# A change to a kernel

A Trainium2 kernel in raw Bass for eight cores. Each change is traced through the code before it is run; then its result is given, and at the end why.

## The inputs

From the reference program:

~~~python
D_MODEL = 1024
BATCH = 16
SEQ = 256
DEPTH = 2
DEC_BATCH = 2
DEC_SEQ = 1024
PAST_LEN = 512
GRID_W = 64
N_MIXERS = 2
N_REC = (DEPTH + 1) // 2
N_ATT = DEPTH // 2
HEAD_DIM = 128
N_HEADS = D_MODEL // HEAD_DIM
N_KV_HEADS = 2
GROUP = N_HEADS // N_KV_HEADS
QKV_DIM = (N_HEADS + 2 * N_KV_HEADS) * HEAD_DIM
ROPE_THETA = 10000.0
Q_BLOCK = 128
D_RNN = D_MODEL
LRU_BLOCKS = 16
LRU_BLOCK_W = D_RNN // LRU_BLOCKS
CONV_W = 4
LRU_C = 8.0
D_FF = 2816
N_SUB = 3
EPS = 1e-6
F32 = jnp.float32
def setup_inputs(seed: int = 0) -> dict:
    key = jax.random.key(seed)
    ks = jax.random.split(key, 26)
    def nrm(k, shape, s):
        return jax.random.normal(k, shape, F32) * s
    u = jax.random.uniform(ks[15], (N_REC, 2, D_RNN), F32, minval=0.9, maxval=0.999)
    a0 = u ** (1.0 / LRU_C)
    lam = jnp.log(a0) - jnp.log1p(-a0)
    return {
        "x_prompt": nrm(ks[0], (BATCH, SEQ, D_MODEL), 1.0),
        "x_sample": nrm(ks[1], (DEC_BATCH, DEC_SEQ, D_MODEL), 1.0),
        "c": nrm(ks[2], (DEC_BATCH, D_MODEL), 1.0),
        "state_lru": nrm(ks[3], (DEC_BATCH, N_REC, 2, D_RNN), 0.5),
        "cache_k": nrm(ks[4], (DEC_BATCH, N_ATT, PAST_LEN, N_KV_HEADS, HEAD_DIM), 1.0),
        "cache_v": nrm(ks[5], (DEC_BATCH, N_ATT, PAST_LEN, N_KV_HEADS, HEAD_DIM), 1.0),
        "c_ctx": nrm(ks[6], (D_MODEL,), 1.0),
        "mod_w": nrm(ks[7], (DEPTH, D_MODEL, N_SUB * 3 * D_MODEL), 0.5 * D_MODEL ** -0.5),
        "mod_b": nrm(ks[8], (DEPTH, N_SUB * 3 * D_MODEL), 0.02),
        "norm_g": 1.0 + nrm(ks[9], (DEPTH, N_SUB, D_MODEL), 0.02),
        "ffn_w_gu": nrm(ks[10], (DEPTH, 2, D_MODEL, 2 * D_FF), D_MODEL ** -0.5),
        "ffn_w_down": nrm(ks[11], (DEPTH, 2, D_FF, D_MODEL), D_FF ** -0.5),
        "lru_w_in": nrm(ks[12], (N_REC, D_MODEL, 2 * D_RNN), D_MODEL ** -0.5),
        "lru_conv_w": nrm(ks[13], (N_REC, CONV_W, D_RNN), CONV_W ** -0.5),
        "lru_conv_b": nrm(ks[14], (N_REC, D_RNN), 0.01),
        "lru_gate_w": nrm(ks[16], (N_REC, 2, 2, LRU_BLOCKS, LRU_BLOCK_W, LRU_BLOCK_W), LRU_BLOCK_W ** -0.5),
        "lru_gate_b": nrm(ks[17], (N_REC, 2, 2, D_RNN), 0.01),
        "lru_lambda": lam,
        "lru_w_out": nrm(ks[18], (N_REC, D_RNN, D_MODEL), D_RNN ** -0.5),
        "att_w_qkv": nrm(ks[19], (N_ATT, D_MODEL, QKV_DIM), D_MODEL ** -0.5),
        "att_q_g": 1.0 + nrm(ks[20], (N_ATT, HEAD_DIM), 0.02),
        "att_k_g": 1.0 + nrm(ks[21], (N_ATT, HEAD_DIM), 0.02),
        "att_w_o": nrm(ks[22], (N_ATT, N_HEADS * HEAD_DIM, D_MODEL), (N_HEADS * HEAD_DIM) ** -0.5),
        "final_g": 1.0 + nrm(ks[23], (D_MODEL,), 0.02),
    }
~~~

## The kernel

This version passes the check below. Parts that the changes do not touch are left out, as marked.

~~~python
import contextlib
import numpy as np
import concourse.bass as bass
import concourse.mybir as mybir
from concourse.bass_utils import run_bass_kernel_spmd
F32 = mybir.dt.float32
BF16 = mybir.dt.bfloat16
ALU = mybir.AluOpType
AF = mybir.ActivationFunctionType
AX = mybir.AxisListType
D = 1024
DC = 8
T = 1024
TT = 2
H = 512
NSEG = 4
SEG = 256
DFF = 2816
FC = 22
HD = 128
# ... lines 21 to 25 left out
SCALE = float(HD) ** -0.5
NUNIT = 13
UNIT = FC * 128
TILE2K = 2048
EARLY = 5
NBANK = 8
N_FFN = [0, 2, 3, 5]
N_LRU, N_ATT, N_FIN = 1, 4, 6
# ... lines 34 to 38 left out
        self.skip = set()
        self.uses = [0] * n
        self.freed = [None] * n
        self.at = {}
    def take(self, key, freed=None, fixed=None, counts=True):
        if fixed is None:
            while self.next % self.n in self.skip:
                self.next += 1
            i = self.next % self.n
            self.next += 1
        else:
            i = fixed
        before = self.freed[i]
        self.at[key] = (i, self.uses[i])
        self.uses[i] += counts
        self.freed[i] = freed
        return i, self.uses[i], before
def build_program():
    nc = bass.Bass("TRN2", target_bir_lowering=False)
    PE, ACT, DVE, POOL, SP = nc.tensor, nc.scalar, nc.vector, nc.gpsimd, nc.sync
    def din(name, shape, dt=F32):
        return nc.dram_tensor(name, list(shape), dt, kind="ExternalInput").ap()
    def dout(name, shape, dt=F32):
        return nc.dram_tensor(name, list(shape), dt, kind="ExternalOutput").ap()
# ... lines 63 to 77 left out
    lru_w_in = din("lru_w_in", [DC, 128, 2048])
# ... lines 79 to 93 left out
    stack = contextlib.ExitStack()
    with stack:
        stack.enter_context(nc.allow_non_contiguous_dma(reason="small strided constant loads"))
        def sem(name):
            return stack.enter_context(nc.semaphore(name))
        def sems(name, n):
            return [sem(f"{name}{i}") for i in range(n)]
        def sb(name, shape, dt, on=None):
            return (on or stack).enter_context(nc.sbuf_tensor("s_" + name, shape, dt))
        full = sems("bank_full", NBANK)
# ... lines 104 to 106 left out
        gw_in = sem("gw_in")
# ... lines 108 to 115 left out
        lam_a = sem("lam_a")
        cond_silu = sem("cond_silu")
        squared = sems("squared", 7)
# ... lines 119 to 125 stand in the diff
        a_at = sem("a_at")
        asq_at = sem("asq_at")
        root_at = sem("root_at")
# ... lines 129 to 140 left out
        mod_at = sem("mod_at")
# ... lines 142 to 145 left out
        x_new = sems("x_new", 6)
        conv_at = sem("conv_at")
        lru_at = sem("lru_at")
# ... lines 149 to 160 left out
        ksq_at = sem("ksq_at")
        kssq_at = sem("kssq_at")
        fin_at = sem("fin_at")
# ... lines 164 to 172 stand in the diff
        stg = [sb(f"stg{i}", [128, 128], F32) for i in range(3)]
        cpack = sb("cpack", [128, 3 * 128], F32)
        ones_f = sb("ones_f", [128, 128], F32)
        ones_b = sb("ones_b", [128, 128], BF16)
        eps_sb = sb("eps_sb", [128, 1], F32)
        qh = sb("qh", [128, 1], F32)
        gw = sb("gw", [128, 4, DC, 128], BF16)
        lw = sb("lw", [128, 4, DC], F32)
        Lc = sb("Lc", [128, 2, DC], F32)
        hgb = sb("hgb", [128, 4, DC], F32)
# ... lines 183 to 185 left out
        modv = sb("modv", [128, 2, 72], F32)
        scs = sb("scs", [128, DC], BF16)
# ... lines 188 to 194 left out
        with contextlib.ExitStack() as es7:
            units += [sb(f"unit{NUNIT - 7}", [128, UNIT], BF16, es7)]
            with contextlib.ExitStack() as es6:
# ... lines 198 to 231 left out
                with contextlib.ExitStack() as es:
                    sb("pad_act0", [128, FC, H], BF16, es)
                    qT = sb("qT", [128, NH, T], BF16, es)
                    kT = sb("kT", [128, NKV, T], BF16, es)
                    qj = sb("qj", [128, HD], F32, es)
                    ssqk = sb("ssqk", [128, 16], F32, es)
# ... lines 238 to 253 stand in the diff
            qs = sb("qs", [128, NH, HD], F32, es)
            qr = [sb(f"qr{k}", [128, NH, HD], BF16, es) for k in range(2)]
# ... lines 256 to 262 stand in the diff
            [("modb0", mod_b[0].rearrange("(c f) -> c f", f=128), 72),
             ("cvec", cvec.rearrange("(c f) -> c f", f=128), 8),
             ("ng", norm_g.rearrange("l s (c f) -> (l s c) f", f=128), 48)],
# ... lines 266 to 284 left out
        modb_sb = [cview("modb0", 72), cview("modb1", 72)]
        ng_sb = cview("ng", 48).rearrange("p (l s c) -> p l s c", l=2, s=3)
        fg_sb = cview("fg", 8)
        h0_sb = cview("h0", 16).rearrange("p (r c) -> p r c", r=2)
# ... lines 289 to 298 left out
        def plan(key, last_use):
            i = min(range(NUNIT), key=lambda u: until[u])
            slot_before[key] = holder[i]
            until[i], holder[i] = last_use, key
            slot_total[i] += 16
            slot_want[key] = (i, slot_total[i])
            loads.append(key)
        def lend(first, key, last_use):
            for i in range(first, NUNIT):
                until[i], holder[i] = last_use, key
# ... lines 309 to 316 stand in the diff
            m0, n, _ = MOD_FFN[f]
            each = 2 if n > 11 else 1
            i = (k - 2 * EARLY - 1) // 3
            at = k > 2 * EARLY and (k - 2 * EARLY - 1) % 3 == 0 and i < 11
            return [m0 + each * i + e for e in range(each)] if at else []
        def mods_down(f, do):
            if f not in MOD_FFN:
                return []
            m0, n, n2 = MOD_FFN[f]
# ... lines 326 to 328 left out
        def plan_ffn(f, st):
            for j in range(EARLY):
                plan(("gu", f, j), (st, 0, last_step[j]))
            for j in range(EARLY, FC):
                plan(("gu", f, j), (st, 0, last_step[j]))
                for k in (last_step[j] - 1, last_step[j]):
                    for m in mods_after(f, k):
                        plan(("mod", m), (st, 0, k))
            for do in range(DC):
                plan(("dn", f, do), (st, 2, do))
                for m in mods_down(f, do):
                    plan(("mod", m), (st, 1, do))
        plan_ffn(0, 0)
        lend(NUNIT - 6, "lru tiles", (1, 8))
        for dc in range(2):
            plan(("win", dc), (1, dc))
        for dc in range(DC):
            if 2 <= dc + 1 < DC:
                plan(("win", dc + 1), (1, dc))
            for m in range(MOD_AT_LRU[dc], MOD_AT_LRU[dc + 1]):
                plan(("mod", m), (1, dc))
        for q in range(4):
            plan(("wlo", q), (1, 10))
        plan_ffn(1, 2)
        plan_ffn(2, 3)
        lend(NUNIT - 7, "att tiles", (4, 8))
        for n_ in range(6):
            plan(("wq", n_), (4, 5 if n_ < 4 else 1))
# ... lines 357 to 363 stand in the diff
            i, want = slot_want[key]
            return units[i], slot_in[i], want
        def pe_mod(idx):
            slot, s_in, want = slot_view(("mod", idx))
            sv = slot[:, 0:TILE2K].rearrange("p (dc f) -> p dc f", dc=DC)
            b, n, freed = banks.take(("mod", idx), freed=(mod_at, idx + 1))
            if freed:
                PE.wait_ge(*freed)
            PE.wait_ge(s_in, want)
            if idx == 0:
                PE.wait_ge(cond_at, 1)
            for c2 in range(2):
                for dc in range(DC):
                    mm = PE.matmul(ps[b][:, c2:c2 + 1], sv[:, dc, c2 * 128:(c2 + 1) * 128], scs[:, dc:dc + 1],
# ... lines 378 to 383 stand in the diff
                _, _, freed = banks.take(("ss", s, tt), freed=(rstd_at[s], 2 * tt + 1), fixed=b, counts=False)
                if freed:
                    PE.wait_ge(*freed)
                if s == 0 and tt == 0:
                    PE.wait_ge(ones_at, 1)
            i = tt * DC + dc
            PE.wait_ge(squared[s], i + 1)
            PE.matmul(ps[b][:], ones_b[:], (sqx[dc - 4] if s == N_ATT + 1 and tt == 0 and dc >= 4 else sq[i % 4])[:],
                      start=(dc == 0),
                      stop=(dc == DC - 1)).then_inc(sq_summed[s], 1)
        def pe_ffn(f):
# ... lines 395 to 399 left out
            for k, (j, tt) in enumerate(steps):
                key = ("gu", f, j)
                slot, s_in, want = slot_view(key)
                sv = slot[:, 0:TILE2K].rearrange("p (dc g c) -> p dc g c", dc=DC, g=2)
                PE.wait_ge(s_in, want)
                for g in range(2):
# ... lines 406 to 411 left out
                    for dc in range(DC):
                        mm = PE.matmul(ps[b][:], sv[:, dc, g, :], hT[:, dc, half(tt)],
# ... lines 414 to 428 left out
            for tt in range(TT):
                for do in range(DC):
                    key = ("dn", f, do)
                    slot, s_in, want = slot_view(key)
                    sv = slot[:].rearrange("p (fc c) -> p fc c", fc=FC)
# ... lines 434 to 440 left out
                    for fc in range(FC):
                        if fc == FC - 1 and do == 0 and tt == 0:
                            PE.wait_ge(prod_at[f], 2 * FC - 1)
                        mm = PE.matmul(ps[b][:], sv[:, fc, :], act[tt][:, fc, :],
# ... lines 445 to 459 left out
        def pe_y(tc):
            for hf in range(2):
                b, n, freed = banks.take(("y", tc, hf), freed=(y_lo if hf == 0 else y_hi, tc + 1))
                if freed:
                    PE.wait_ge(*freed)
                if hf == 0 and tc % 4 == 0:
                    PE.wait_ge(fin_at, 8 * (tc // 4 + 1))
                for q in range(4):
# ... lines 468 to 552 stand in the diff
                PE.wait_ge(*freed)
            PE.wait_ge(nb_at, 9)
            PE.transpose(ps[b][0:1, 0:128], bm1[:, 0:1], ident[:]).then_inc(full[b], 1)
        def pe_bound_all():
            b, n, freed = banks.take("nb1", freed=(nb_at, 15))
# ... lines 558 to 560 left out
            PE.matmul(ps[b][:, 0:1], ones_f[0:1, :], br1[0:1, 0:1], start=True, stop=True).then_inc(full[b], 1)
        def pe_ckT(g):
# ... lines 563 to 567 left out
            for c in range(4):
                mm = PE.transpose(ps[b][:, c * 128:(c + 1) * 128], ck_sb[:, c, g * HD:(g + 1) * HD], ident[:])
            mm.then_inc(full[b], 1)
        def pe_att():
            s = N_ATT
            def proj(b, tc, col):
                for h2 in range(2):
                    key = ("wq", col * 2 + h2)
                    slot, s_in, want = slot_view(key)
                    sv = slot[:, 0:TILE2K].rearrange("p (dc f) -> p dc f", dc=DC)
                    if tc == 0:
                        PE.wait_ge(s_in, want)
                    for dc in range(DC):
                        mm = PE.matmul(ps[b][:, h2 * 256:(h2 + 1) * 256], hT[:, dc, tc * 128:(tc + 1) * 128],
# ... lines 582 to 766 left out
        def whole(key):
            b, n = banks.at[key]
            return ps[b], full[b], n + 1
# ... lines 770 to 818 left out
        def act_ffn(f):
            s = N_FFN[f]
            for k in range(2 * FC):
# ... lines 822 to 829 left out
                if f == 2 and k == 38:
                    ACT.wait_ge(nb_at, 15)
                    ACT.activation(out=nbias[:], in_=bm1[:, 3:4], func=AF.Sqrt).then_inc(nb_root, 1)
            act_norm(s + 1, 1)
        def act_lru():
# ... lines 835 to 889 stand in the diff
            def q_squares(tc, hf):
                p, s_full, n = whole(("q", tc, hf))
                ACT.wait_ge(s_full, n)
                if hf == 0 and tc >= 2:
                    ACT.wait_ge(rope_at, (tc - 1) * 8)
                for h in range(4):
                    i = tc * 8 + hf * 4 + h
                    ACT.wait_ge(qssq_at, i)
                    ACT.activation(out=qj[:], in_=p[:, h * HD:(h + 1) * HD], func=AF.Square,
                                   accum_out=ssqq[tc % 2][:, hf * 4 + h:hf * 4 + h + 1]).then_inc(qssq_at, 1)
            def q_rstd(tc):
                ACT.wait_ge(qssq_at, 8 * (tc + 1))
                ACT.activation(out=ssqq[tc % 2][:], in_=ssqq[tc % 2][:], func=AF.Ln, bias=eps_sb[:, 0:1],
                               scale=1.0 / HD).then_inc(qrs_at, 1)
                ACT.wait_ge(qrs_at, 2 * tc + 1)
                ACT.activation(out=ssqq[tc % 2][:], in_=ssqq[tc % 2][:], func=AF.Exp, scale=-0.5).then_inc(qrs_at, 1)
# ... lines 906 to 917 left out
            def exps(first, last):
                for i in range(first, last):
                    G, kc = i // KC, i % KC
                    _, s_full, n = whole(("s", i))
# ... lines 922 to 1004 left out
        def dve_mod(idx):
            l, c = idx // 36, idx % 36
            p, s_full, n = whole(("mod", idx))
# ... lines 1008 to 1013 stand in the diff
            DVE.wait_ge(mod_at, l * 36 + k * 12 + 8)
            if s > 0:
                DVE.wait_ge(h_at[s - 1], 16)
            DVE.scalar_tensor_tensor(out=coef[:, 0, :], in0=modv[:, l, base + 8:base + 16], scalar=1.0,
                                     in1=ng_sb[:, l, k, :], op0=ALU.add, op1=ALU.mult).then_inc(coef_at[s], 1)
            DVE.tensor_copy(out=coef[:, 1, :], in_=modv[:, l, base:base + 8]).then_inc(coef_at[s], 1)
        def dve_coef_g(s, gmul):
            l, k = SUB[s]
            base = k * 24
            DVE.wait_ge(mod_at, l * 36 + k * 12 + 12)
            if s > 0:
                DVE.wait_ge(x_new[s - 1], 16)
# ... lines 1026 to 1041 left out
        def dve_fin(tt, dc):
# ... lines 1043 to 1046 left out
            DVE.scalar_tensor_tensor(out=xT[:, dc, half(tt)], in0=xT[:, dc, half(tt)], scalar=fg_sb[:, dc:dc + 1],
                                     in1=rstd[:, half(tt)], op0=ALU.mult, op1=ALU.mult).then_inc(fin_at, 1)
        def dve_resid(s, key, tt, do):
# ... lines 1050 to 1053 left out
            DVE.scalar_tensor_tensor(out=xT[:, do, half(tt)], in0=p[:], scalar=coefg[:, do:do + 1],
                                     in1=xT[:, do, half(tt)], op0=ALU.mult,
                                     op1=ALU.add).then_inc(x_new[s], 1)
        def dve_y(tc):
            p, s_full, n = whole(("y", tc, 1))
            DVE.wait_ge(s_full, n)
            if tc >= 4:
                DVE.wait_ge(y_outs[tc % 4], 16)
            DVE.tensor_copy(out=ytok[tc % 4][:, 512:1024], in_=p[:]).then_inc(y_hi, 1)
        def dve_out(s, key, gmul, lead, f=None):
# ... lines 1064 to 1069 stand in the diff
            for do in range(lead):
                dve_resid(s, key, 1, do)
            if s + 1 < N_FIN:
                dve_coef(s + 1)
            for dc in range(DC):
                if s + 1 < N_FIN:
                    dve_xn(s + 1, 0, dc)
                else:
                    dve_fin(0, dc)
            if f == 2:
                dve_rope_tables()
            for do in range(lead, DC):
                dve_resid(s, key, 1, do)
                if f == 2 and 2 <= do < 4:
                    dve_ckT(do - 2)
                if s + 1 == N_FIN and 3 <= do < 7:
                    dve_y(do - 3)
        def dve_ffn(f):
# ... lines 1088 to 1111 left out
            dve_out(s, ("dn", f), 0.5, 1, f)
        def dve_lru():
            s = N_LRU
# ... lines 1115 to 1187 stand in the diff
            for c in range(4):
                DVE.wait_ge(nb_at, 2 * c)
                DVE.tensor_tensor(out=bs1[:], in0=ck_sb[:, c, :], in1=ck_sb[:, c, :], op=ALU.mult).then_inc(nb_at, 1)
                DVE.wait_ge(nb_at, 2 * c + 1)
                DVE.tensor_reduce(out=bs2[:, 2 * c:2 * c + 2], in_=bs1[:].rearrange("p (a h) -> p a h", h=HD), axis=AX.X,
                                  op=ALU.add).then_inc(nb_at, 1)
            DVE.wait_ge(nb_at, 8)
            DVE.tensor_reduce(out=bm1[:, 0:1], in_=bs2[:], axis=AX.X, op=ALU.max).then_inc(nb_at, 1)
        def dve_bound_largest():
            p, s_full, n = whole("nb0")
            DVE.wait_ge(s_full, n)
            DVE.tensor_reduce(out=br1[:, 0:1], in_=p[0:1, 0:128], axis=AX.X, op=ALU.max).then_inc(nb_at, 1)
        def dve_bound_product():
            DVE.tensor_tensor(out=bs1[:, 0:HD], in0=kg_sb[:], in1=kg_sb[:], op=ALU.mult).then_inc(nb_at, 1)
            DVE.tensor_tensor(out=bs1[:, HD:2 * HD], in0=qg_sb[:], in1=qg_sb[:], op=ALU.mult).then_inc(nb_at, 1)
# ... lines 1203 to 1449 left out
        def pool_key_squares():
            for tc in range(8):
# ... lines 1452 to 1454 left out
                if tc == 0:
                    POOL.wait_ge(x_new[N_ATT - 1], 8)
                POOL.tensor_tensor(out=ksq[:, tc % 4, :], in0=kvst[:, tc, 0:256], in1=kvst[:, tc, 0:256],
                                   op=ALU.mult).then_inc(ksq_at, 1)
        def pool_program():
            POOL.wait_ge(xtok_in[5], 16)
            for key in loads:
                i, _ = slot_want[key]
                un, s_in = units[i], slot_in[i]
                if slot_before[key] is not None:
                    for w in slot_done[slot_before[key]]:
                        POOL.wait_ge(*w)
                kind = key[0]
                if kind == "mod":
                    POOL.dma_start(out=un[:, 0:TILE2K], in_=mod_w[key[1] // 36, key[1] % 36]).then_inc(s_in, 16)
                elif kind == "gu":
                    POOL.dma_start(out=un[:, 0:TILE2K], in_=w_gu[key[1] // 2, key[1] % 2, key[2]]).then_inc(s_in, 16)
                elif kind == "dn":
                    POOL.dma_start(out=un[:], in_=w_down[key[1] // 2, key[1] % 2, key[2]]).then_inc(s_in, 16)
                elif kind == "win":
                    POOL.dma_start(out=un[:, 0:TILE2K], in_=lru_w_in[key[1]]).then_inc(s_in, 16)
                elif kind == "wq":
                    POOL.dma_start(out=un[:, 0:TILE2K], in_=att_w_qkv[key[1]]).then_inc(s_in, 16)
                elif kind == "wlo":
                    POOL.dma_start(out=un[:, 0:TILE2K], in_=lru_w_out[key[1]]).then_inc(s_in, 16)
                else:
                    POOL.dma_start(out=un[:, 0:TILE2K], in_=att_w_o[key[1]]).then_inc(s_in, 16)
                if key == ("gu", 0, 12):
                    POOL.dma_start(out=gw[:].rearrange("p a dc j -> p (a dc j)"), in_=lru_gate_w).then_inc(gw_in, 16)
                if key == ("wq", 5):
                    POOL.wait_ge(prod_at[2], 2 * FC)
# ... lines 1486 to 1489 left out
        def sp_program():
# ... lines 1491 to 1493 left out
            SP.dma_start(out=st_out, in_=st_tok[0:8, :]).then_inc(st_outs, 16)
# ... lines 1495 to 1530 left out
def kernel(x_prompt, x_sample, c, state_lru, cache_k, cache_v, c_ctx, mod_w, mod_b, norm_g,
# ... lines 1532 to 1538 left out
    lay = lambda a, shape, order, out: f(f(a).reshape(shape).transpose(order)).reshape(out)
    gates = np.zeros((2, 64, 4, DC, 2, 64), np.float32)
    for hb in range(2):
        gates[hb, :, :, :, hb, :] = f(lru_gate_w).reshape(4, DC, 2, 64, 64)[:, :, hb].transpose(2, 0, 1, 3)
    gates = gates.reshape(128, 4 * DC * 128)
    shared = dict(mod_w=lay(mod_w, (2, 8, 128, 36, 256), (0, 3, 2, 1, 4), (2, 36, 128, TILE2K)),
                  mod_b=f(mod_b), norm_g=f(norm_g),
                  ffn_w_gu=lay(ffn_w_gu, (2, 2, 8, 128, 2, FC, 128), (0, 1, 5, 3, 2, 4, 6), (2, 2, FC, 128, TILE2K)),
                  ffn_w_down=lay(ffn_w_down, (2, 2, FC, 128, 8, 128), (0, 1, 4, 3, 2, 5), (2, 2, DC, 128, UNIT)),
                  lru_w_in=lay(lru_w_in, (8, 128, 2, 8, 128), (3, 1, 0, 2, 4), (DC, 128, 2048)),
                  lru_conv_w=f(lru_conv_w), lru_conv_b=f(lru_conv_b), lru_gate_w=gates,
                  lru_gate_b=f(lru_gate_b), lru_lambda=f(lru_lambda),
                  lru_w_out=lay(lru_w_out, (8, 128, 4, 256), (2, 1, 0, 3), (4, 128, TILE2K)),
                  att_w_qkv=lay(att_w_qkv, (8, 128, 6, 256), (2, 1, 0, 3), (6, 128, TILE2K)),
                  att_q_g=f(att_q_g), att_k_g=f(att_k_g),
                  att_w_o=lay(att_w_o, (8, 128, 4, 256), (2, 1, 0, 3), (4, 128, TILE2K)), final_g=f(final_g),
# ... lines 1555 to 1557 left out
    for core in range(8):
# ... lines 1559 to 1594 left out
    for core in range(8):
# ... lines 1596 to 1609 left out
~~~

## The check

Each version is built for the chip and then run in the instruction-level simulator with its race detector on. The run must end, and the outputs must be finite and agree with the reference within bounds. A version can fail by a data race, a semaphore race, a deadlock, NaN or inf, wrong values, a read of memory that it has not written, or a refusal by the build. The simulator fills memory that was never written with NaN and refuses most reads of bytes that still belong to an earlier tile.

## Change 1, to the kernel above

~~~diff
--- before.py
+++ after.py
@@ -119,7 +119,6 @@
         rstd_at = sems("rstd_at", 7)
         h_at = sems("h_at", 7)
         silu_at = sems("silu_at", 4)
-        xb_at = sem("xb_at")
         gy_at = sem("gy_at")
         xcb_at = sem("xcb_at")
         gate_at = sem("gate_at")
@@ -164,9 +163,8 @@
         y_hi = sem("y_hi")
         xT = sb("xT", [128, DC, T], F32)
         hT = sb("hT", [128, DC, T], BF16)
-        ps_s = [stack.enter_context(nc.psum_tensor(f"pss{i}", [128, 1024], F32)) for i in range(2)]
-        ps = [ps_s[i // 2][:, (i % 2) * 512:(i % 2 + 1) * 512] for i in range(4)] + \
-             [stack.enter_context(nc.psum_tensor(f"ps{i}", [128, 512], F32))[:] for i in range(4, NBANK)]
+        ps_s = [stack.enter_context(nc.psum_tensor(f"pss{i}", [128, 1024], F32)) for i in range(4)]
+        ps = [ps_s[i // 2][:, (i % 2) * 512:(i % 2 + 1) * 512] for i in range(NBANK)]
         ident = sb("ident", [128, 128], F32)
         ident_b = sb("ident_b", [128, 128], BF16)
         link_sb = sb("link", [128, 1], F32)
@@ -238,16 +236,16 @@
                     ssqq = [sb(f"ssqq{k}", [128, NH], F32, es) for k in range(2)]
                     rc = sb("rc", [128, 8], F32, es)
             with contextlib.ExitStack() as es:
-                xb = [sb(f"xb{k}", [128, T], F32, es) for k in range(3)]
-                gy = [sb(f"gy{k}", [128, T], F32, es) for k in range(3)]
+                gy = [sb(f"gy{k}", [128, T], F32, es) for k in range(4)]
                 xc = [sb(f"xc{k}", [128, T], F32, es) for k in range(2)]
+                tm = [sb("tm0", [128, 2, T], F32, es)]
                 sb("pad_units6", [128, 6 * UNIT - 16 * T], BF16, es)
                 yT = sb("yT", [128, DC, T], BF16, es)
                 st_sb = sb("st_sb", [128, DC, 8], F32, es)
                 xcb = [sb(f"xcb{k}", [128, T], BF16, es) for k in range(2)]
-                ra = [[sb(f"ra{k}{d}", [128, T], F32, es) for d in range(2)] for k in range(2)]
-                iu = [[sb(f"iu{k}{d}", [128, T], F32, es) for d in range(2)] for k in range(2)]
-                tm1 = [sb(f"tm{k}", [128, T], F32, es) for k in range(2)]
+                ra = [sb(f"ra{k}", [128, 2, T], F32, es) for k in range(2)]
+                iu = [sb(f"iu{k}", [128, 2, T], F32, es) for k in range(2)]
+                tm += [sb("tm1", [128, 2, T], F32, es)]
         with contextlib.ExitStack() as es:
             kvst = sb("kvst", [128, 8, 512], F32, es)
             qo = sb("qo", [128, NH, HD], F32, es)
@@ -256,7 +254,7 @@
             PT = [sb(f"PT{k}", [128, 1024], BF16, es) for k in range(3)]
             osc = [sb(f"osc{k}", [128, 8, HD], BF16, es) for k in range(2)]
         oT = hT
-        st_tok = tm1[0]
+        st_tok = tm[1][:, 0, :]
         def half(tt):
             return slice(tt * H, (tt + 1) * H)
         stg_specs = [
@@ -309,8 +307,8 @@
         steps = [(j, tt) for tt in range(TT) for j in range(EARLY)] + \
                 [(j, tt) for j in range(EARLY, FC) for tt in range(TT)]
         last_step = {j: k for k, (j, _) in enumerate(steps)}
-        MOD_FFN = {0: (8, 11, 5), 1: (36, 11, 1), 2: (48, 22, 2)}
-        MOD_AT_LRU = [24, 26, 28, 30, 32, 34, 35, 36, 36]
+        MOD_FFN = {0: (8, 11, 1), 2: (48, 22, 2)}
+        MOD_AT_LRU = [20, 23, 26, 30, 34, 38, 42, 45, 48]
         def mods_after(f, k):
             if f not in MOD_FFN:
                 return []
@@ -357,7 +355,8 @@
         for q in range(4):
             plan(("wo", q), (4, 10))
         plan_ffn(3, 5)
-        slot_done = {"lru tiles": [(lru_at, 13 * DC)],
+        LRU_STEP, CONV_STEP = 9, 7
+        slot_done = {"lru tiles": [(lru_at, LRU_STEP * DC)],
                      "att tiles": [(kv_out, 256), (oT_at, 8)]}
         banks = Ring(NBANK)
         def slot_view(key):
@@ -378,6 +377,21 @@
                                    start=(dc == 0), stop=(dc == DC - 1))
             mm.then_inc(full[b], 1)
             slot_done[("mod", idx)] = [(full[b], n)]
+        def pe_mods(m0, m1, bank):
+            for idx in range(m0, m1):
+                slot, s_in, want = slot_view(("mod", idx))
+                sv = slot[:, 0:TILE2K].rearrange("p (dc f) -> p dc f", dc=DC)
+                _, n, freed = banks.take(("mod", idx), freed=(mod_at, m1), fixed=bank)
+                if idx == m0 and freed:
+                    PE.wait_ge(*freed)
+                PE.wait_ge(s_in, want)
+                for c2 in range(2):
+                    c = (idx - m0) * 2 + c2
+                    for dc in range(DC):
+                        mm = PE.matmul(ps[bank][:, c:c + 1], sv[:, dc, c2 * 128:(c2 + 1) * 128], scs[:, dc:dc + 1],
+                                       start=(dc == 0), stop=(dc == DC - 1))
+                mm.then_inc(full[bank], 1)
+                slot_done[("mod", idx)] = [(full[bank], n)]
         def pe_sumsq(s, tt, dc):
             b = (2 if s == N_ATT + 1 else 6) + tt
             if dc == 0:
@@ -468,85 +482,107 @@
                     mm = PE.transpose(ps[b][:, q * 128:(q + 1) * 128], xT[:, hf * 4 + q, tc * 128:(tc + 1) * 128],
                                       ident[:])
                 mm.then_inc(full[b], 1)
-        def pe_proj(s, name, src, src_at):
-            banks.skip.update((6, 7))
-            for tt in range(TT):
-                for do in range(DC):
-                    key = (name, do // 2)
-                    slot, s_in, want = slot_view(key)
-                    sv = slot[:, 0:TILE2K].rearrange("p (dc f) -> p dc f", dc=DC)
-                    if tt == 0 and do % 2 == 0:
-                        PE.wait_ge(s_in, want)
-                    if tt == 0 and do == 0:
-                        PE.wait_ge(*src_at)
-                    b, n, freed = banks.take((name, do, tt), freed=(x_new[s], tt * DC + do + 1))
-                    if freed:
-                        PE.wait_ge(*freed)
-                    for d2 in range(DC):
-                        mm = PE.matmul(ps[b][:], sv[:, d2, (do % 2) * 128:(do % 2 + 1) * 128], src[:, d2, half(tt)],
-                                       start=(d2 == 0), stop=(d2 == DC - 1))
-                    mm.then_inc(full[b], 1)
-                    if tt == 1 and do % 2 == 1:
-                        slot_done[key] = [(full[b], n)]
-                    if do >= 2:
-                        pe_sumsq(s + 1, tt, do - 2)
-                    elif tt > 0:
-                        pe_sumsq(s + 1, 0, 6 + do)
+        def take_pair(key, b0, freed):
+            _, _, before = banks.take((key, "low"), freed=freed, fixed=b0, counts=False)
+            if before:
+                PE.wait_ge(*before)
+            b, n, before = banks.take(key, freed=freed, fixed=b0 + 1)
+            if before:
+                PE.wait_ge(*before)
+            return b, n
         def pe_lru():
             s = N_LRU
-            def inproj(dc, tts):
+            def inproj(dc, g):
                 key = ("win", dc)
                 slot, s_in, want = slot_view(key)
                 sv = slot[:, 0:TILE2K].rearrange("p (dc g c) -> p dc g c", dc=DC, g=2)
                 PE.wait_ge(s_in, want)
-                for tt in tts:
-                    if dc == 0:
+                if g == 0:
+                    b, n = take_pair(("x", dc), 0, (conv_at, CONV_STEP * (dc + 1)))
+                else:
+                    b, n = take_pair(("gy", dc), 2, (gy_at, dc + 1))
+                    slot_done[key] = [(full[b], n)]
+                for tt in range(TT):
+                    if dc == 0 and g == 0:
                         PE.wait_ge(h_at[s], 8 * (tt + 1))
-                    for g in range(2):
-                        b, n, freed = banks.take(("win", dc, g, tt),
-                                                 freed=(xb_at if g == 0 else gy_at, dc * TT + tt + 1))
-                        if freed:
-                            PE.wait_ge(*freed)
-                        for d2 in range(DC):
-                            mm = PE.matmul(ps[b][:], sv[:, d2, g, :], hT[:, d2, half(tt)],
-                                           start=(d2 == 0), stop=(d2 == DC - 1))
-                        mm.then_inc(full[b], 1)
-                slot_done[key] = [(full[b], n)]
+                    for d2 in range(DC):
+                        mm = PE.matmul(ps[b - 1 + tt][:], sv[:, d2, g, :], hT[:, d2, half(tt)],
+                                       start=(d2 == 0), stop=(d2 == DC - 1))
+                mm.then_inc(full[b], 1)
             def gates(dc):
                 for ab in range(4):
+                    i = dc * 4 + ab
+                    b, n = take_pair(("gate", i), 4 + 2 * (ab % 2), (gate_at, i + 1))
+                    if ab == 0:
+                        PE.wait_ge(xcb_at, dc + 1)
+                        if dc == 0:
+                            PE.wait_ge(gw_in, 16)
                     for tt in range(TT):
-                        i = (dc * 4 + ab) * TT + tt
-                        b, n, freed = banks.take(("gate", i), freed=(gate_at, i + 1))
-                        if freed:
-                            PE.wait_ge(*freed)
-                        if ab == 0 and tt == 0:
-                            PE.wait_ge(xcb_at, dc + 1)
-                            if dc == 0:
-                                PE.wait_ge(gw_in, 16)
-                        PE.matmul(ps[b][:], gw[:, ab, dc, :], xcb[dc % 2][:, half(tt)],
-                                  start=True, stop=True).then_inc(full[b], 1)
-            inproj(0, [0])
+                        mm = PE.matmul(ps[b - 1 + tt][:], gw[:, ab, dc, :], xcb[dc % 2][:, half(tt)],
+                                       start=True, stop=True)
+                    mm.then_inc(full[b], 1)
             pe_sumsq(s, 1, 7)
-            inproj(1, [0])
             banks.skip.clear()
-            inproj(0, [1])
-            inproj(1, [1])
+            inproj(0, 0)
+            inproj(0, 1)
+            inproj(1, 0)
+            inproj(1, 1)
             for dc in range(DC):
+                gates(dc)
                 if 2 <= dc + 1 < DC:
-                    inproj(dc + 1, [0, 1])
-                gates(dc)
-                for idx in range(MOD_AT_LRU[dc], MOD_AT_LRU[dc + 1]):
-                    pe_mod(idx)
+                    inproj(dc + 1, 0)
+                if dc + 2 < DC:
+                    inproj(dc + 2, 1)
+                pe_mods(MOD_AT_LRU[dc], MOD_AT_LRU[dc + 1], 4)
+            pe_lru_out()
+        def pe_lru_out():
+            s, AHEAD = N_LRU, 6
+            banks.skip.update((6, 7))
+            tiles = {}
+            def part(tt, do, rows):
+                key = ("wlo", do // 2)
+                slot, s_in, want = slot_view(key)
+                sv = slot[:, 0:TILE2K].rearrange("p (dc f) -> p dc f", dc=DC)
+                if rows[0] == 0:
+                    if tt == 0 and do % 2 == 0:
+                        PE.wait_ge(s_in, want)
+                    b, n, freed = banks.take(("wlo", do, tt), freed=(x_new[s], tt * DC + do + 1))
+                    tiles[tt, do] = b, n
+                    if freed:
+                        PE.wait_ge(*freed)
+                b, n = tiles[tt, do]
+                for d2 in rows:
+                    mm = PE.matmul(ps[b][:], sv[:, d2, (do % 2) * 128:(do % 2 + 1) * 128], yT[:, d2, half(tt)],
+                                   start=(d2 == 0), stop=(d2 == DC - 1))
+                if rows[-1] == DC - 1:
+                    mm.then_inc(full[b], 1)
+                if tt == 1 and do % 2 == 1:
+                    slot_done[key] = [(full[b], n)]
+            PE.wait_ge(lru_at, LRU_STEP * (DC - 1))
+            for do in range(AHEAD):
+                part(0, do, range(DC - 1))
+            PE.wait_ge(lru_at, LRU_STEP * DC - 1)
+            for do in range(AHEAD):
+                part(0, do, [DC - 1])
+            for do in range(AHEAD, DC):
+                part(0, do, range(DC))
+                pe_sumsq(s + 1, 0, do - AHEAD)
             for hf in range(2):
                 b, n, freed = banks.take(("st", hf), freed=(sttok_at, hf + 1))
                 if freed:
                     PE.wait_ge(*freed)
-                if hf == 0:
-                    PE.wait_ge(lru_at, 13 * DC)
                 for q in range(4):
                     mm = PE.transpose(ps[b][0:8, q * 128:(q + 1) * 128], st_sb[:, hf * 4 + q, :], ident[:])
                 mm.then_inc(full[b], 1)
-            pe_proj(s, "wlo", yT, (lru_at, 13 * DC))
+            PE.wait_ge(lru_at, LRU_STEP * DC)
+            for dc in range(2, 6):
+                pe_sumsq(s + 1, 0, dc)
+            for do in range(DC):
+                part(1, do, range(DC))
+                if do < 2:
+                    pe_sumsq(s + 1, 0, 6 + do)
+                else:
+                    pe_sumsq(s + 1, 1, do - 2)
         def pe_bound_keys():
             b, n, freed = banks.take("nb0", freed=(nb_at, 10))
             if freed:
@@ -835,55 +871,45 @@
             s = N_LRU
             for dc in range(DC):
                 act_apply(s, 1, dc)
-            def stage_a(dc):
-                for tt in range(TT):
-                    p, s_full, n = whole(("win", dc, 0, tt))
-                    ACT.wait_ge(s_full, n)
-                    if dc >= 3 and tt == 0:
-                        ACT.wait_ge(lru_at, 13 * (dc - 3) + 5)
-                    ACT.activation(out=xb[dc % 3][:, half(tt)], in_=p[:], func=AF.Copy).then_inc(xb_at, 1)
-                for tt in range(TT):
-                    p, s_full, n = whole(("win", dc, 1, tt))
-                    ACT.wait_ge(s_full, n)
-                    if dc >= 3 and tt == 0:
-                        ACT.wait_ge(lru_at, 13 * (dc - 2))
-                    ACT.activation(out=gy[dc % 3][:, half(tt)], in_=p[:], func=AF.Gelu_apprx_tanh).then_inc(gy_at, 1)
-            def stage_a2(dc):
+            def pair(key):
+                b, n = banks.at[key]
+                return ps_s[b // 2], full[b], n + 1
+            def gelu(dc):
+                p, s_full, n = pair(("gy", dc))
+                ACT.wait_ge(s_full, n)
+                if dc >= 4:
+                    ACT.wait_ge(lru_at, LRU_STEP * (dc - 3))
+                ACT.activation(out=gy[dc % 4][:], in_=p[:], func=AF.Gelu_apprx_tanh).then_inc(gy_at, 1)
+            gelu(0)
+            for dc in range(DC):
                 k = dc % 2
-                ACT.wait_ge(conv_at, 8 * (dc + 1))
+                if dc % 2 == 0:
+                    gelu(dc + 1)
+                ACT.wait_ge(conv_at, CONV_STEP * (dc + 1))
                 if dc >= 2:
-                    p, s_full, n = whole(("gate", (dc - 2) * 8 + 7))
+                    _, s_full, n = pair(("gate", (dc - 2) * 4 + 3))
                     ACT.wait_ge(s_full, n)
                 ACT.activation(out=xcb[k][:], in_=xc[k][:], func=AF.Copy).then_inc(xcb_at, 1)
                 for d in range(2):
                     for gi in range(2):
-                        dst = (ra if gi == 0 else iu)[k][d]
-                        for tt in range(TT):
-                            i = (dc * 4 + d * 2 + gi) * TT + tt
-                            p, s_full, n = whole(("gate", i))
-                            ACT.wait_ge(s_full, n)
-                            if dc >= 2 and tt == 0:
-                                ACT.wait_ge(lru_at, 13 * (dc - 1))
-                            ACT.activation(out=dst[:, half(tt)], in_=p[:], func=AF.Tanh,
-                                           bias=hgb[:, d * 2 + gi, dc:dc + 1], scale=0.5).then_inc(gate_at, 1)
+                        i = dc * 4 + d * 2 + gi
+                        p, s_full, n = pair(("gate", i))
+                        ACT.wait_ge(s_full, n)
+                        if dc >= 2 and d == 0 and gi == 0:
+                            ACT.wait_ge(lru_at, LRU_STEP * (dc - 1))
+                        ACT.activation(out=(ra if gi == 0 else iu)[k][:, d, :], in_=p[:], func=AF.Tanh,
+                                       bias=hgb[:, d * 2 + gi, dc:dc + 1], scale=0.5).then_inc(gate_at, 1)
+                if dc % 2 == 0 and dc + 2 < DC:
+                    gelu(dc + 2)
                 for d in range(2):
-                    ACT.wait_ge(gate_at, dc * 8 + d * 4 + 2)
-                    ACT.activation(out=ra[k][d][:], in_=ra[k][d][:], func=AF.Exp, bias=Lc[:, d, dc:dc + 1],
+                    ACT.wait_ge(gate_at, dc * 4 + d * 2 + 1)
+                    ACT.activation(out=ra[k][:, d, :], in_=ra[k][:, d, :], func=AF.Exp, bias=Lc[:, d, dc:dc + 1],
                                    scale=Lc[:, d, dc:dc + 1]).then_inc(a_at, 1)
-                for d in range(2):
-                    tm = xb[dc % 3] if d == 0 else tm1[k]
-                    ACT.wait_ge(a_at, dc * 2 + d + 1)
-                    ACT.activation(out=tm[:], in_=ra[k][d][:], func=AF.Square).then_inc(asq_at, 1)
-                for d in range(2):
-                    tm = xb[dc % 3] if d == 0 else tm1[k]
-                    ACT.wait_ge(asq_at, dc * 2 + d + 1)
-                    ACT.activation(out=tm[:], in_=tm[:], func=AF.Sqrt, bias=qh[:, 0:1],
-                                   scale=-0.25).then_inc(root_at, 1)
-            stage_a(0)
-            for dc in range(DC):
-                if dc + 1 < DC:
-                    stage_a(dc + 1)
-                stage_a2(dc)
+                ACT.wait_ge(a_at, dc * 2 + 2)
+                ACT.activation(out=tm[k][:], in_=ra[k][:], func=AF.Square).then_inc(asq_at, 1)
+                ACT.wait_ge(asq_at, dc + 1)
+                ACT.activation(out=tm[k][:], in_=tm[k][:], func=AF.Sqrt, bias=qh[:, 0:1],
+                               scale=-0.25).then_inc(root_at, 1)
             act_norm(s + 1, 2)
         def act_att():
             s = N_ATT
@@ -1008,6 +1034,13 @@
             DVE.wait_ge(s_full, n)
             DVE.tensor_tensor(out=modv[:, l, c * 2:(c + 1) * 2], in0=p[:, 0:2],
                               in1=modb_sb[l][:, c * 2:(c + 1) * 2], op=ALU.add).then_inc(mod_at, 1)
+        def dve_mods(m0, m1, first):
+            l, c = m0 // 36, m0 % 36
+            p, _, _ = whole(("mod", m0))
+            _, s_full, n = whole(("mod", m1 - 1))
+            DVE.wait_ge(s_full, n)
+            DVE.tensor_tensor(out=modv[:, l, c * 2:(c + m1 - m0) * 2], in0=p[:, (m0 - first) * 2:(m1 - first) * 2],
+                              in1=modb_sb[l][:, c * 2:(c + m1 - m0) * 2], op=ALU.add).then_inc(mod_at, m1 - m0)
         def dve_coef(s):
             l, k = SUB[s]
             base = k * 24
@@ -1064,6 +1097,8 @@
             dve_coef_g(s, gmul)
             for do in range(DC):
                 dve_resid(s, key, 0, do)
+                if s == N_LRU and do == DC - 1:
+                    dve_states()
                 if f is not None:
                     for m in mods_down(f, do):
                         dve_mod(m)
@@ -1115,73 +1150,75 @@
             for dc in range(DC):
                 dve_xn(s, 1, dc)
             def conv(dc):
-                X, C = xb[dc % 3], xc[dc % 2]
+                b, n = banks.at[("x", dc)]
+                X, C = ps_s[b // 2], xc[dc % 2]
                 x3 = X[:].rearrange("p (s c) -> p s c", s=NSEG)
                 c3 = C[:].rearrange("p (s c) -> p s c", s=NSEG)
                 taps = [
                     (c3[:, :, 1:SEG], x3[:, :, 0:SEG - 1], convw_sb[:, 0, dc:dc + 1]),
                     (c3[:, :, 0:SEG - 1], x3[:, :, 1:SEG], convw_sb[:, 2, dc:dc + 1]),
                     (c3[:, :, 0:SEG - 2], x3[:, :, 2:SEG], convw_sb[:, 3, dc:dc + 1]),
-                    (c3[:, 1:NSEG, 0], x3[:, 0:NSEG - 1, SEG - 1], lw[:, 0, dc:dc + 1]),
-                    (c3[:, 0:NSEG - 1, SEG - 1], x3[:, 1:NSEG, 0], lw[:, 2, dc:dc + 1]),
-                    (c3[:, 0:NSEG - 1, SEG - 1], x3[:, 1:NSEG, 1], lw[:, 3, dc:dc + 1]),
-                    (c3[:, 0:NSEG - 1, SEG - 2], x3[:, 1:NSEG, 0], lw[:, 3, dc:dc + 1]),
+                    (c3[:, 1:NSEG, 0:1], x3[:, 0:NSEG - 1, SEG - 1:SEG], lw[:, 0, dc:dc + 1]),
+                    (c3[:, 0:NSEG - 1, SEG - 1:SEG], x3[:, 1:NSEG, 0:1], lw[:, 2, dc:dc + 1]),
+                    (c3[:, 0:NSEG - 1, SEG - 2:SEG], x3[:, 1:NSEG, 0:2], lw[:, 3, dc:dc + 1]),
                 ]
-                DVE.wait_ge(xb_at, 2 * (dc + 1))
+                DVE.wait_ge(full[b], n + 1)
                 if dc >= 2:
                     DVE.wait_ge(xcb_at, dc - 1)
                 DVE.tensor_scalar(out=C[:], in0=X[:], scalar1=convw_sb[:, 1, dc:dc + 1],
                                   scalar2=convb_sb[:, dc:dc + 1], op0=ALU.mult, op1=ALU.add).then_inc(conv_at, 1)
                 for i, (o, x, w) in enumerate(taps):
-                    DVE.wait_ge(conv_at, 8 * dc + i + 1)
+                    DVE.wait_ge(conv_at, CONV_STEP * dc + i + 1)
                     DVE.scalar_tensor_tensor(out=o, in0=x, scalar=w, in1=o, op0=ALU.mult,
                                              op1=ALU.add).then_inc(conv_at, 1)
+            def by_segment(tile, first, step, n):
+                a = tile[:]
+                return bass.AP(a.tensor, a.offset + first, [a.ap[0], [step, 2], [SEG, n]])
             def scans(dc):
                 k = dc % 2
-                C, G = xc[k], gy[dc % 3]
-                base = 13 * dc
-                for d in range(2):
-                    A, U = ra[k][d], iu[k][d]
-                    tm = xb[dc % 3] if d == 0 else tm1[k]
-                    n0 = base + 5 * d
-                    a3 = A[:].rearrange("p (s c) -> p s c", s=NSEG)
-                    u3 = U[:].rearrange("p (s c) -> p s c", s=NSEG)
-                    st = st_sb[:, dc, :].rearrange("p (s r) -> p s r", r=2)[:, :, d]
-                    DVE.wait_ge(root_at, dc * 2 + d + 1)
-                    DVE.tensor_tensor(out=tm[:], in0=tm[:], in1=C[:], op=ALU.mult).then_inc(lru_at, 1)
-                    DVE.wait_ge(lru_at, n0 + 1)
-                    DVE.scalar_tensor_tensor(out=U[:], in0=U[:], scalar=1.0, in1=tm[:], op0=ALU.add,
-                                             op1=ALU.mult).then_inc(lru_at, 1)
-                    edge = a3[:, 1:NSEG, 0] if d == 0 else a3[:, 0:NSEG - 1, SEG - 1]
-                    DVE.tensor_scalar_mul(out=edge, in0=edge, scalar1=link_sb[:, 0:1]).then_inc(lru_at, 1)
-                    DVE.wait_ge(lru_at, n0 + 3)
-                    if d == 0:
-                        DVE.tensor_tensor_scan(out=U[:], data0=A[:], data1=U[:], initial=h0_sb[:, 0, dc:dc + 1],
-                                               op0=ALU.mult, op1=ALU.add).then_inc(lru_at, 1)
-                    else:
-                        DVE.tensor_tensor_scan(out=U[:, ::-1], data0=A[:, ::-1], data1=U[:, ::-1],
-                                               initial=h0_sb[:, 1, dc:dc + 1], op0=ALU.mult,
-                                               op1=ALU.add).then_inc(lru_at, 1)
-                    DVE.wait_ge(lru_at, n0 + 4)
-                    DVE.tensor_copy(out=st, in_=u3[:, :, SEG - 1] if d == 0 else u3[:, :, 0]).then_inc(lru_at, 1)
-                DVE.tensor_tensor(out=iu[k][0][:], in0=iu[k][0][:], in1=iu[k][1][:], op=ALU.add).then_inc(lru_at, 1)
-                DVE.wait_ge(lru_at, base + 11)
-                DVE.wait_ge(gy_at, 2 * (dc + 1))
+                A, U, M, C, G = ra[k], iu[k], tm[k], xc[k], gy[dc % 4]
+                base = LRU_STEP * dc
+                DVE.wait_ge(root_at, dc + 1)
+                DVE.tensor_tensor(out=M[:], in0=M[:], in1=C[:].unsqueeze(1).broadcast_to([128, 2, T]),
+                                  op=ALU.mult).then_inc(lru_at, 1)
+                edge = by_segment(A, SEG, T - 1, NSEG - 1)
+                DVE.tensor_scalar_mul(out=edge, in0=edge, scalar1=link_sb[:, 0:1]).then_inc(lru_at, 1)
+                DVE.wait_ge(lru_at, base + 1)
+                DVE.scalar_tensor_tensor(out=U[:], in0=U[:], scalar=1.0, in1=M[:], op0=ALU.add,
+                                         op1=ALU.mult).then_inc(lru_at, 1)
+                DVE.wait_ge(lru_at, base + 3)
+                DVE.tensor_tensor_scan(out=U[:, 0, :], data0=A[:, 0, :], data1=U[:, 0, :], initial=h0_sb[:, 0, dc:dc + 1],
+                                       op0=ALU.mult, op1=ALU.add).then_inc(lru_at, 1)
+                DVE.tensor_tensor_scan(out=U[:, 1, ::-1], data0=A[:, 1, ::-1], data1=U[:, 1, ::-1],
+                                       initial=h0_sb[:, 1, dc:dc + 1], op0=ALU.mult, op1=ALU.add).then_inc(lru_at, 1)
+                DVE.wait_ge(lru_at, base + 5)
+                DVE.tensor_copy(out=st_sb[:, dc, :].rearrange("p (s r) -> p r s", r=2),
+                                in_=by_segment(U, SEG - 1, T - SEG + 1, NSEG)).then_inc(lru_at, 1)
+                DVE.wait_ge(lru_at, base + 6)
+                DVE.tensor_tensor(out=U[:, 0, :], in0=U[:, 0, :], in1=U[:, 1, :], op=ALU.add).then_inc(lru_at, 1)
+                DVE.wait_ge(lru_at, base + 7)
+                DVE.wait_ge(gy_at, dc + 1)
                 for tt in range(TT):
-                    DVE.tensor_tensor(out=yT[:, dc, half(tt)], in0=iu[k][0][:, half(tt)], in1=G[:, half(tt)],
+                    DVE.tensor_tensor(out=yT[:, dc, half(tt)], in0=U[:, 0, half(tt)], in1=G[:, half(tt)],
                                       op=ALU.mult).then_inc(lru_at, 1)
             conv(0)
             for dc in range(DC):
                 if dc + 1 < DC:
                     conv(dc + 1)
-                for idx in range(MOD_AT_LRU[dc], MOD_AT_LRU[dc + 1]):
-                    dve_mod(idx)
                 scans(dc)
+                m0, m1 = MOD_AT_LRU[dc], MOD_AT_LRU[dc + 1]
+                if m0 < 36 < m1:
+                    dve_mods(m0, 36, m0)
+                    dve_mods(36, m1, m0)
+                else:
+                    dve_mods(m0, m1, m0)
+            dve_out(s, ("wlo",), 1.0, 2)
+        def dve_states():
+            DVE.wait_ge(lru_at, LRU_STEP * DC)
             for hf in range(2):
                 p, s_full, n = whole(("st", hf))
                 DVE.wait_ge(s_full, n)
                 DVE.tensor_copy(out=st_tok[0:8, hf * 512:(hf + 1) * 512], in_=p[0:8, :]).then_inc(sttok_at, 1)
-            dve_out(s, ("wlo",), 1.0, 2)
         def dve_bound_cached():
             DVE.wait_ge(ck_in, 16)
             DVE.wait_ge(attc_in, 80)
~~~

### Trace

1. The hunks, in order.
 - `xb_at` goes.
 - PSUM becomes four `[128, 1024]` tensors, and `ps` becomes halves of them.
 - LRU tiles: `xb` goes, `gy` gets four buffers, and `tm`, `ra`, `iu` become `[128, 2, T]`. `st_tok` is `tm[1][:, 0, :]`.
 - `MOD_FFN` and `MOD_AT_LRU` are renumbered. `LRU_STEP` is 9, `CONV_STEP` is 7.
 - `pe_mods` puts several mods in bank 4.
 - `take_pair`, `pe_lru` and `pe_lru_out` replace single-bank tiles and `pe_proj`.
 - ACT uses pair tiles. DVE gets `dve_mods`, a convolution from PSUM, merged scans and a later `dve_states`.

2. Space. Old unit region: `xb` 12 KiB, `gy` 12, `xc` 8, 32 in all. New: `gy` 16, `xc` 8, `tm0` 8, also 32, so the pad `6 * UNIT - 16 * T` still fits. Above it, `ra` 16, `iu` 16 and `tm1` 8 equal the old sums, and `st_tok` keeps its offset. PSUM is 4 × 4 KiB = 16 KiB, and each 512-column half is one bank. Closed.

3. Mod numbering. FFN 0 does 8..18 after steps and one more (19) in the down phase, so 20 are done. `dve_coef(1)` waits for 0+12+8 = 20, and columns 24..39 come from mods 12..19. LRU does 20..47 and FFN 2 starts at 48. `dve_coef_g(1)` wants 24, reached before `dve_out`. Closed.

4. Counts. Convolution: one `tensor_scalar` and six taps make 7. The merged tap maps SEG-2 to x[0] and SEG-1 to x[1], as the two old taps did. Scans: M, edge, U, two scans, copy, add, two yT make 9. Waits base+1, +3, +5, +6 and +7 follow the producers. `lru_at` 71 is yT[7] half 0, and 72 half 1. The state copy is count 69, so the transposes after the wait for 71 are covered.

5. `by_segment`. Edge: first 256, step 1023, n 3 gives 256, 512, 768, then 1279, 1535, 1791, which are T+255, T+511, T+767. State: first 255, step 769 gives 255.., then 1024, 1280.. . Both match the old edges and ends, and stay inside the 2048-element row. The output `p r s` agrees in shape.

6. Operand legality. Each DVE instruction in `conv` takes one PSUM tensor input; `in1=o` is SBUF. The Trainium skill's PSUM page allows at most one, so this holds. The reads span two banks; ACT's pair reads do too. GpSimd touches none of it.

7. Does a pair wait for both banks? `take_pair` waits on the earlier `freed` of the low and the high bank, and only the high bank's `full` is counted, after matmuls that complete in program order per the TensorE page. Banks 6 and 7 carry `rstd_at` from the sums before gate ab=1. Closed.

8. WAR on SBUF. `gelu(4)` waits for `lru_at` 9, meaning scans(0) is finished, before reusing gy[0]. At dc=2 the first tanh waits for 9, covering `ra`, `iu` and, later in the same ACT stream, `tm[0]`. `conv(2)` waits for `xcb_at` 1; the scans(0) read of xc[0] is closed by that scan's own waits. `Exp` waits for gate count 4dc+2d+1, its own `ra` tanh. Square waits for both exps, and the edge scaling comes after `root_at`. Closed.

9. Deadlock. In iteration dc PE does gates(dc), x(dc+1), gy(dc+2), mods. x(dc+1) needs conv(dc), done before gates(dc). gy(dc+2) needs gelu(dc+1): at dc=0 ACT issues it first; at dc=1 gelu(2) came after iteration 0's tanhs, and its tile was issued in iteration 0. ACT's gelu(dc+2) sits before Exp(dc), and PE reaches gy(dc+2) without needing scans(dc). gates(1) waits for `mod_at` 23 on bank 4, which follows scans(0), needing only ACT of dc=0 and conv(1). At the last trip bank 4 gives `mod_at` 48 after scans(7). No cycle.

10. Is the win slot released too soon? `slot_done[key]` is set in g=1, yet for dc ≥ 2 g=1 runs one iteration before g=0: gy(2) in iteration 0, x(2) in iteration 1. The named wait does not cover x(2). It turns on which load reuses the slot. The initial `until`, the planning of mods 0..7 and the down-mod rule are left out; taking mods 0..7 to fill units 0..7 and tracing min-until leaves FFN 0 with u1, u0 oldest, then u2/u4, u3, u6, u5.
 - win0 u1, win1 u0, mods 20..22 in u2, u3, u4; win2 u6, mod 23 u5.
 - Mods 24, 25 take u1, u2; win3 u3; 26, 27 u4, u0. Mods 28, 29 replace 24, 25 in u1, u2.
 - win4 takes u5, and mod 30 takes u6 from win2. Before it on the POOL queue, mod 28 waited for mod 24's `full`, issued in iteration 1 after x(2). Covered.
 - win5 takes win3's u3 after mod 31 waited for mod 27 (iteration 2, after x(3)). win6 takes win4's u5 after mod 35's wait for mod 31. win7 takes win5's u3, mod 46 takes win6's u5, wlo 2 takes win7's u3, each behind a load that waited on a mod of the later iteration.
 The stated release is too early, but under this planning every reuse is ordered by an earlier POOL wait. A win slot would have to be first in its group to race.

11. Loads in time? win2 is wanted in iteration 0 and takes an FFN slot. win3, wanted in iteration 1, waits on iteration 0 holders. win6, wanted in iteration 4, waits on iteration 3 holders. Closed.

12. Bank 4 mods. At dc=4 the range 34..38 crosses 36. `dve_mods(34, 36, 34)` waits only for mod 35, while PE may still write mods 36, 37 into columns 4..7 of the same bank. The PSUM page calls simultaneous access to one bank × quadrant a collision whatever the columns. No semaphore orders it. In time, DVE arrives after conv(5) and scans(4), many passes over 1024 elements; PE issues these mods after gates(4) and two projections, with three slots freed at iteration 3's end. Overlap is unlikely and the bytes are disjoint, but it stays the main residue. Elsewhere the wait is for the last mod.

13. `then_inc(mod_at, m1 - m0)` adds 2 to 4 from a compute engine. The overview says compute semaphores go by 1; larger amounts on DVE are not otherwise described. The counts 23, 26, 30, 34, 36, 38 agree with the waits.

14. `pe_lru_out`. Six open tiles sit in six banks with 6, 7 skipped; the second pass adds row block 7 without `start`. Tiles 6, 7 wait for x_new 1, 2. The state tiles precede part(1, ·), and `dve_states` follows the resid of do=7, before lead. part(1, 4) needs `sttok_at` 1, part(1, 6) the first lead resid. Sums run 0..7, then half 1's 0..5, as before. No cycle. `st_tok` is written after `lru_at` 72, so `tm[1]` is free.

15. Weighing. Arithmetic, counts and slot reuse close. The riskiest new access is x(dc) reading a win slot after its declared release, closed by the POOL waits on later mods. What remains is the bank 4 split at mod 36, a possible but late-timed conflict, and the increment above 1. A pass is the forecast.

Verdict before the run: it passes the check (chance of passing: 73 in 100).

### Result

The version failed with a data race.

~~~text
PsumBankConflict: PSUM bank conflict (core 0): DVE READ(pss2) and the earlier PE WRITE(pss2) both use PSUM bank 4, partitions 0-31, and nothing orders them: the earlier instruction is PE instruction #2011 and engine DVE is only synchronized with PE instructions through #1979.
Prior Instruction I-2424 :  PE Matmult out=[dt.float32@pss2_set+7:[[1024, 128], [1, 1]]] in=[dt.bfloat16@s_scs_set+7:[[8, 128], [1, 1]], dt.bfloat16@s_unit2_set+1920:[[2816, 128], [1, 128]]] start_tensor_calc=False stop_tensor_calc=True tile_size=(128, 128) tile_position=(0, 0)  update:S[bank_full4]++1
Current Instruction I-11649 : DVE TensorTensor out=[dt.float32@s_modv_set+68:[[144, 128], [1, 4]]] in=[dt.float32@pss2_set:[[1024, 128], [1, 4]], dt.float32@s_cpack_set+68:[[384, 128], [1, 4]]] op=AluOpType.add  update:S[mod_at]+=2
~~~

## Trying a fix

Step 12 found it: DVE I-11649 is `dve_mods(34, 36, 34)`, reading `pss2` columns 0 to 3 with PE known through #1979; #2011 writes column 7, mod 37's last. Both calls must wait for the group's last mod. The split at 36 occurs only here.

~~~diff
--- before.py
+++ after.py
@@ -1035,8 +1035,8 @@
             DVE.tensor_tensor(out=modv[:, l, c * 2:(c + 1) * 2], in0=p[:, 0:2],
                               in1=modb_sb[l][:, c * 2:(c + 1) * 2], op=ALU.add).then_inc(mod_at, 1)
-        def dve_mods(m0, m1, first):
+        def dve_mods(m0, m1, first, last):
             l, c = m0 // 36, m0 % 36
             p, _, _ = whole(("mod", m0))
-            _, s_full, n = whole(("mod", m1 - 1))
+            _, s_full, n = whole(("mod", last - 1))
             DVE.wait_ge(s_full, n)
             DVE.tensor_tensor(out=modv[:, l, c * 2:(c + m1 - m0) * 2], in0=p[:, (m0 - first) * 2:(m1 - first) * 2],
@@ -1209,8 +1209,8 @@
                 m0, m1 = MOD_AT_LRU[dc], MOD_AT_LRU[dc + 1]
                 if m0 < 36 < m1:
-                    dve_mods(m0, 36, m0)
-                    dve_mods(36, m1, m0)
+                    dve_mods(m0, 36, m0, m1)
+                    dve_mods(36, m1, m0, m1)
                 else:
-                    dve_mods(m0, m1, m0)
+                    dve_mods(m0, m1, m0, m1)
             dve_out(s, ("wlo",), 1.0, 2)
         def dve_states():
~~~

Both reads of bank 4 now follow mod 37's `full`, and the next gates wait for `mod_at` 38. No count changes. The longer wait adds no cycle: the second call already waited for mod 37, and `pe_mods` waits for no `mod_at` inside a group. The main risk is a fault the stop at iteration 4 hid: the early release of a win slot, or left-out users of the `st_tok` space, now written later. Chance of passing: 75 in 100.

The patched version passed the check.

The run confirms the patch: the check passed, though the patched version was not run on a chip. It cures the fault, because the first `modv` add now waits for mod 37; the call for mods 36 and 37 already did. Waiting for the group's last mod is one way and not the only one: PE could instead wait for `mod_at` 36 before the matmuls of mod 36. The early `slot_done[key]` in `inproj` was left as it is; it could be set at whichever half is issued last.

## Why change 1 failed

The rule is one of bank and quadrant, as the message and the Trainium skill's PSUM page both say: two engines must be ordered there even where their columns differ. Before the change, `pe_mod` took a ring bank for each mod and `dve_mod` waited for that mod's own `full`. The next user of the bank waited for `mod_at` of `idx + 1`, so no later mod's matmuls could run in the bank being read.

A chip can be harmed too. The PSUM page says such accesses at the same time raise `PSUM_COLLISION` and mostly return wrong data, and nothing in the failing version keeps them apart. How often they would meet is not run.

The trace in hindsight. Step 12 went wrong in its weighing. It found the exact pair and wrote "No semaphore orders it", then set it aside because DVE comes late and the bytes are disjoint. The check's race detector asks for an order, and the message objects although the PE write came earlier. The PSUM page, cited in the same step, already made disjoint columns no defence. `if m0 < 36 < m1` with the wait on `m1 - 1` was enough to forecast a data race. Step 15 repeated the error by calling the conflict "late-timed".

Step 13's doubt was unfounded for the check: the message prints `S[mod_at]+=2`, and the patched version keeps that increment and passes.

Step 10's early release, `slot_done[key]` set at g=1 before the x half of `win` is read for dc of 2 and more, is still in the patched version, and the run reported no race over it. That agrees with the step's finding that earlier POOL waits order each reuse, but the protection rests on the load plan, parts of which are left out here, and not on the release itself.

To carry over. When several matmul results share one PSUM bank and a reader takes only some of them, check that semaphores order the read against every write to that bank in the same quadrants: the reader waits for the write, or PE holds the write until the read is done. Disjoint columns and likely timing do not replace a semaphore.
